# A change to a kernel

A Trainium2 kernel in raw Bass. Each change is traced through the code before it is run; then its result is given, and at the end why.

## The inputs

From the reference program:

~~~python
D_MODEL = 1024
BATCH = 1
SEQ = 256
DEPTH = 2
GRID_W = 64
CTX_LEN = 256
EPS = 1e-6
F_FLOOR = 1e-20
N_MOD = 6
HG_WIDTH = 512
HG_HEADS = 4
HG_DIM = HG_WIDTH // HG_HEADS
CHUNK = 16
SC_WIDTH = 512
SC_HALF = SC_WIDTH // 2
CONV_W = 3
IN_COLS = 5 * HG_WIDTH + 3 * SC_WIDTH
SPLITS = tuple(HG_WIDTH * i for i in range(1, 6)) + (5 * HG_WIDTH + SC_WIDTH, 5 * HG_WIDTH + 2 * SC_WIDTH)
PEER_HEADS = 8
PEER_QDIM = 256
PEER_HALF = PEER_QDIM // 2
N_KEYS = 128
N_EXPERTS = N_KEYS * N_KEYS
PEER_TOPK = 16
PEER_BLOCK = 128
N_MIXERS = 3
N_LAYERS_A = (DEPTH + 2) // N_MIXERS
N_LAYERS_B = (DEPTH + 1) // N_MIXERS
N_LAYERS_C = DEPTH // N_MIXERS
HEAD_DIM = 64
N_HEADS = D_MODEL // (2 * HEAD_DIM)
V_HEAD_DIM = 2 * HEAD_DIM
Q_BLOCK = 128
ROPE_THETA = 10000.0
D_FF = 4 * D_MODEL
HYENA_EMB_DIM = 33
HYENA_FILTER_ORDER = 64
HYENA_SHORT_WIDTH = 3
HYENA_DECAY_TARGET = 1e-2
HYENA_FAST_DECAY_PCT = 0.3
HYENA_SLOW_DECAY_PCT = 1.5
CONV_WIDTH = 31
NORM_EPS = 1e-6
LN_EPS = 1e-5
def setup_inputs(seed=0):
    out = dict(first_inputs(seed))
    for name, value in second_inputs(seed + 1).items():
        if name != "x":
            out[name + "_2"] = value
    return out
def setup_inputs(seed=0):
    import zlib
    import numpy as np
    out = dict(_drawn_inputs(seed))
    spreads = {}
    factors = {'ctx': 15.378,
     'c_ctx': 6.63,
     'norm_mlp_post_2': 2.872,
     'attn_lambda_2': 8.0,
     'attn_subln_2': 21.499,
     'hy_b_in_2': 4.31,
     'hy_b_short_2': 5.367,
     'hy_filt_freq_2': 3.697,
     'hy_b_out_2': 64.0,
     'norm_mix_pre_2': 2.779,
     'norm_mix_post_2': 2.839}
    for name, (base, spread) in spreads.items():
        noise = np.random.default_rng([zlib.crc32(name.encode()), seed]).standard_normal(out[name].shape)
        drawn = base * np.exp(spread * noise) if base else spread * noise
        out[name] = jnp.asarray(drawn.astype(out[name].dtype))
    for name, factor in factors.items():
        out[name] = (out[name] * factor).astype(out[name].dtype)
    return out
~~~

## The kernel

This version passes the check below. Parts that the changes do not touch are left out, as marked.

~~~python
from contextlib import ExitStack
import itertools
import numpy as np
import concourse.bass as bass
from concourse import mybir
from concourse.alu_op_type import AluOpType as ALU
ACT = mybir.ActivationFunctionType
AX = mybir.AxisListType.X
F32 = mybir.dt.float32
F32R = mybir.dt.float32r
U32 = mybir.dt.uint32
U8 = mybir.dt.uint8
P = 128
T = 256
NT = T // P
D = 1024
KT = D // P
CW = 512
GRID_W = 64
HEADS = 4
HW = 512
LEVELS = 8
PH, PK, TOPK = 8, 128, 16
# ... lines 24 to 31 left out
EMB, ORDER = 33, 64
SLOTS = 6
# ... lines 34 to 37 left out
        self.eng, self.sem, self.n = eng, sem, 0
    def do(self, ins):
        self.n += 1
        ins.then_inc(self.sem, 1)
    def settle(self):
        self.eng.wait_ge(self.sem, self.n)
class Linear:
    def __init__(self, src, n, g0, e0, gens, split, m0, count):
        self.src, self.n, self.g0, self.e0, self.gens = src, n, g0, e0, gens
        self.split, self.m0 = split, m0
        self.count = count
def program(nc, A, out):
# ... lines 50 to 56 left out
    def sem(name):
        return ctx.enter_context(nc.semaphore(name))
    with ctx:
        ring = sb("ring", [P, 2, KT, CW])
        xs = sb("xs", [P, NT, D])
        cs = sb("cs", [P, NT, D])
        hA, hB = sb("hA", [P, NT, D]), sb("hB", [P, NT, D])
        hT = sb("hT", [P, KT, T])
        vec = sb("vec", [P, 3, D])
        GAIN, SCALE, SHIFT = range(3)
        GATE = SCALE
# ... lines 68 to 70 left out
        mean_mat = sb("mean_mat", [P, P])
        masks = sb("masks", [P, LEVELS - 1, P], U8)
        iota16 = sb("iota16", [P, TOPK])
        states = sb("states", [P, 2, HEADS, P])
# ... lines 75 to 78 left out
        stat = sb("stat", [P, 16])
        eps = sb("eps", [P, 1])
        ARENA = 27776
        arena = sb("arena", [P, ARENA])
        W_HI = 2 * (FF // P) * T + NT * D
        hT_hi, hT_lo = rounded("hT_hi", [P, KT, T], "hT"), rounded("hT_lo", [P, KT, T], "hB")
# ... lines 85 to 88 left out
        ps = ctx.enter_context(nc.psum_tensor("ps", [P, 8, 512], F32))
# ... lines 90 to 106 left out
        QUARTERS = 4
# ... lines 108 to 113 left out
        ring_done = sem("ring_done")
        bank_free = sem("bank_free")
# ... lines 116 to 121 left out
        vec_full = sem("vec_full")
        vec_used = sem("vec_used")
        normed = sem("normed")
        tr_done = sem("tr_done")
        tr_out = sem("tr_out")
        lev_ready = sem("lev_ready")
        lev_mm = sem("lev_mm")
        scan_ready = sem("scan_ready")
        o_done = sem("o_done")
        o_sq = sem("o_sq")
        o_ms = sem("o_ms")
        o_root = sem("o_root")
        kr_turned = sem("kr_turned")
        kr_out = sem("kr_out")
        st_done = sem("st_done")
        st_out = sem("st_out")
        mix_ready = sem("mix_ready")
        resid = sem("resid")
        subk_in = sem("subk_in")
        score_mm = sem("score_mm")
        score_out = sem("score_out")
# ... lines 143 to 146 left out
        peer_out = sem("peer_out")
        gathers_sent = sem("gathers_sent")
        uv_full = [sem(f"uv_full{s}") for s in range(SLOTS)]
# ... lines 150 to 152 left out
        diag_ready = sem("diag_ready")
# ... lines 154 to 159 stand in the diff
        tab_in = sem("tab_in")
# ... lines 161 to 192 left out
        ms_ready = sem("ms_ready")
        root_ready = sem("root_ready")
# ... lines 195 to 198 left out
        def linear(src, n, gens=None, split=False):
# ... lines 200 to 215 left out
        L_mod, L_in, L_out, L_wq = {}, {}, {}, {}
# ... lines 217 to 255 left out
        rows = {}
# ... lines 257 to 271 left out
        rows["m_0"] = [(GAIN, A["norm_mlp_post"][0]), (GATE, mod(2, X, 5))]
        rows["n_h"] = pre(3, X, A["norm_mix_pre"][1], 0)
# ... lines 274 to 282 stand in the diff
        norm_buf = {s: hB if s in ("n_x0", "p_x0", "n_x1", "n_kv") else hA for s in norm_order}
        norm_no = {s: j for j, s in enumerate(norm_order)}
        turn_no = {s: j for j, s in enumerate(
# ... lines 286 to 290 left out
        resid_no = {s: j for j, s in enumerate(
            ["r_c0", "r_x0", "r_x1", "final", "o_0", "m_0", "o_1", "m_1"])}
        PARTS = 4
        HQ, NQ = PH // PARTS, NSEL // PARTS
        SEGS = [(0, 0, 0, NSEL), (0, 1, 0, NQ), (1, 0, 0, NSEL), (1, 1, 0, NSEL), (0, 1, NQ, NSEL),
# ... lines 296 to 298 left out
        SELS = [(w, t, n, j) for j, (w, t, lo, hi) in enumerate(SEGS) for n in range(lo, hi)]
        SEG_END = list(itertools.accumulate(hi - lo for _, _, lo, hi in SEGS))
        PAIRS = [n // 2 for n in SEG_END]
        FIRST_PAIRS, ALL_PAIRS = PAIRS[4], PAIRS[6]
        def on_pe(j):
            return (j % 2 == 1 and SELS[j][3] not in (3, 6)) or j < 24
        pe_upto = list(itertools.accumulate((on_pe(j) for j in range(len(SELS))), initial=0))
        dve_upto = [j - n for j, n in enumerate(pe_upto)]
# ... lines 307 to 333 left out
        TIMES = {1: Times(4, 8, 10), 3: Times(PAIRS[3], PAIRS[3] + 3, PAIRS[3] + 5)}
# ... lines 335 to 343 left out
        SF, KF, SB, KB, Q, QF, QB, G, CG, BG = [a.take(HEADS, T) for _ in range(10)]
        HV = Q
        OSQ, ORS = SF, SB
        att = a.take(NT, HEADS, T)
        ivN = a.take(NT, HW)
        mixT = hT
        KRN = arena[:, 8 * 1024:10 * 1024].rearrange("p (d s h k) -> p d s h k", d=2, s=NT, h=HEADS)
        assert a.at <= MAIN
        a = Area()
        qrT = a.take(2 * PH, T)
        subk = a.take(2 * PH, PK)
        sc = a.take(2 * PH, PK)
        sc2 = [sc, qrT.rearrange("p j t -> p (j t)")[:, 0:2 * PH * PK].rearrange("p (j k) -> p j k", k=PK)]
# ... lines 357 to 373 left out
        uv = a.take(SLOTS, 2 * D)
# ... lines 375 to 380 stand in the diff
        a = Area()
# ... lines 382 to 462 left out
        def run(*stages):
            for stage in stages:
                for _ in stage:
                    pass
# ... lines 467 to 478 left out
        def _(sp):
# ... lines 480 to 488 left out
            def weights(L):
# ... lines 490 to 493 left out
                else:
# ... lines 495 to 500 stand in the diff
                    sp.dma_start(vec[:, row, :], src.partition_broadcast(P)).then_inc(vec_full, 16)
# ... lines 502 to 512 left out
            def modulation0(lo, hi):
                for L, c in L_mod0[lo:hi]:
                    weights(L)
                    sp.wait_ge(mod_stored[c % 2], 16 * (c // 2 + 1))
                    sp.dma_start(mod_io[0:2, c % 2, :], A["b_mod4"][0, c * CW:(c + 1) * CW].partition_broadcast(2)
                                 ).then_inc(bias_in[c % 2], 16)
            def modulated0(n):
                for s in range(2):
                    sp.wait_ge(mod_stored[s], 16 * (n // 2 + 1))
            def peer_weights(name, p):
                load_rows(name)
                sp.dma_start(subk, A["subkT"][p // 2]).then_inc(subk_in, 16)
                weights(L_wq[p])
            modulation0(0, 6)
            modulated0(4)
# ... lines 528 to 577 left out
        def _(pe):
            pe.sem_inc(ring_done, 2)
            def enter(L, u, i=0, e=None):
                g = L.g0 + u
                if L.split:
                    pe.wait_ge(low_done, i * (2 * QUARTERS) + QUARTERS * (L.m0 + u + 1))
                else:
                    pe.wait_ge(ring_full[g % 2], i * 16 + 16 * L.count[u])
                if e is not None:
                    pe.wait_ge(bank_free, i * 2 + (e + 1))
                return g % 2
# ... lines 589 to 643 left out
            def turn_quarter(src, r, q, bank):
                t, half = q // 2, q % 2
                for j in range(4):
                    k = 4 * half + j
                    mm = pe.transpose(ps[:, bank, j * P:(j + 1) * P], src[:, t, k * P:(k + 1) * P], ident[:, :])
                mm.then_inc(tr_done, 1)
# ... lines 650 to 657 left out
            def turned(name):
                pe.wait_ge(tr_out, 4 * (turn_no[name] + 1))
                if name in parts_of:
                    pe.wait_ge(tr_low, 4 * (low_no[name] + 1))
            def turn_norm(name):
                turn(name, norm_buf[name], normed, lambda t: NT * norm_no[name] + t + 1)
                turned(name)
            def turn_pieces(name, src, ready, value, slot):
                r = turn_no[name]
                for t in range(NT):
                    yield slot + t
                    pe.wait_ge(ready, value(t))
                    for half in range(2):
                        q = 2 * t + half
                        pe.wait_ge(tr_out, 4 * r + max(q - 1, 0))
                        turn_quarter(src, r, q, 4 + half)
                yield slot + NT
# ... lines 675 to 680 stand in the diff
                    for k in range(KT):
                        mm = pe.matmul(ps[0:2, 2 * (L.e0 % 2), :], condS[:, k, 0:2], ring[:, s, k, :],
                                       start=k == 0, stop=k == KT - 1)
                    mm.then_inc(ring_done, 1)
# ... lines 685 to 698 left out
            def attend(m, heads):
                for h in heads:
                    for st in range(NT):
                        mm = pe.matmul(out_of(h), ivN[:, st, h * P:(h + 1) * P], att[:, st, h, :], start=st == 0,
                                       stop=m == 0 and st == NT - 1)
                    if m != 0:
                        pe.matmul(out_of(h), states[:, 0, h, :], QF[:, h, :], start=False, stop=False)
                        mm = pe.matmul(out_of(h), states[:, 1, h, :], QB[:, h, :], start=False, stop=True)
                return mm
            def mean_square(n, bank):
                pe.wait_ge(o_sq, n + 1)
                osq = OSQ.rearrange("p h t -> p (h t)")
# ... lines 711 to 725 stand in the diff
                                           iv[:, st, h * P:(h + 1) * P], start=st == 0, stop=st == NT - 1)
                mm.then_inc(st_done, 1)
                pe.wait_ge(st_out, k + 1)
            def level(base, i):
                pe.wait_ge(lev_ready, base + i + 1)
                for h in range(HEADS):
                    cols = slice(h * P, (h + 1) * P)
# ... lines 733 to 747 left out
            def mixer0():
# ... lines 749 to 768 left out
                for c in range(3, 8):
# ... lines 770 to 772 left out
                    if c < 7:
# ... lines 774 to 785 stand in the diff
                    e = L.e0 + c
# ... lines 787 to 801 left out
            def level_pieces(m):
                times, base = TIMES[m], {1: 9, 3: 18}[m]
                for i in range(LEVELS + 1):
                    yield times.level[i]
                    level(base, i)
# ... lines 807 to 818 left out
            def back_pieces(m):
                at = TIMES[m].tail
                yield at
                pe.wait_ge(scan_ready, 2)
                attend(m, range(2))
                yield at + 1
# ... lines 825 to 833 stand in the diff
                e = L.e0 + c
                s = enter(L, c, 0, e) if b == 0 else (L.g0 + c) % 2
                o = ps[:, 2 * (e % 2) + b // 2, (b % 2) * T:(b % 2 + 1) * T]
                for k in range(KT):
                    mm = pe.matmul(o, ring[:, s, k, b * P:(b + 1) * P], hT[:, k, :], start=k == 0, stop=k == KT - 1)
                if b == 3:
                    mm.then_inc(ring_done, 1)
            def score(p, c):
# ... lines 842 to 850 left out
            def peer_pieces(p, first):
                for c in range(first, 4):
                    for b in range(4):
                        yield WQ[p][c][b]
                        query(p, c, b)
                        if b == 2 and c > first:
                            yield WQ[p][c - 1][3] + 2
                            score(p, c - 1)
                yield WQ[p][3][3] + 2
# ... lines 860 to 869 stand in the diff
                stop = pe_upto[j + 1] == pe_upto[SEG_END[seg]]
                pe.wait_ge(diag_ready, pe_upto[j + 1])
# ... lines 872 to 977 left out
            def early_mods():
                yield 6
# ... lines 980 to 999 stand in the diff
                if c < 2:
# ... lines 1001 to 1021 stand in the diff
            turn_norm("n_q")
            tokens(L_qkv, hT)
            turn("q", qN, heads_in, lambda t: t + 1)
            turn("kx", kxN, heads_in, lambda t: NT + t + 1)
            pe.wait_ge(tr_out, 4 * (turn_no["kx"] + 1))
# ... lines 1027 to 1061 left out
        def _(act):
            st = Steps(act, act_step)
            roots = [0]
            def root(col):
                roots[0] += 1
                act.wait_ge(ms_ready, roots[0])
                act.activation(stat[:, col:col + NT], stat[:, col:col + NT], ACT.Sqrt, bias=eps[:, 0:1]).then_inc(root_ready, 1)
            def turn_norm(name):
                root(0)
                turn_parts(name)
# ... lines 1072 to 1078 left out
            def chunk_there(L, c):
                act.wait_ge(ring_done, L.g0 + c + 3)
# ... lines 1081 to 1087 left out
            def split_high(L, c):
                s = (L.g0 + c) % 2
                for q in range(QUARTERS):
                    ks = slice(q * KT // QUARTERS, (q + 1) * KT // QUARTERS)
                    act.wait_ge(part_full[s][q], 16 * L.count[c])
                    act.activation(w_hi[:, s, ks, :], ring[:, s, ks, :], ACT.Copy).then_inc(high_done, 1)
# ... lines 1094 to 1100 left out
            def turn_parts(name):
                if name in parts_of:
                    split_high(parts_of[name], 0)
                    turn(name, hT_hi)
                    split_high(parts_of[name], 1)
                else:
                    turn(name, hT)
# ... lines 1108 to 1110 left out
            def turn_copy(name, dst, q, bank):
                t, half = q // 2, q % 2
                act.wait_ge(tr_done, 4 * turn_no[name] + q + 1)
                act.activation(dst[:, 4 * half:4 * half + 4, t * P:(t + 1) * P],
                               ps[:, bank, :].rearrange("p (j t) -> p j t", j=4), ACT.Copy).then_inc(tr_out, 1)
# ... lines 1116 to 1150 left out
            def take_chunk(L, c):
# ... lines 1152 to 1155 left out
                else:
                    dst, func = {4: (CG, ACT.Copy), 5: (HV, ACT.Copy), 6: (BG, ACT.Copy), 7: (G, ACT.Silu)}[c]
                    copy_features(L, c, dst, func)
                after(L, c)
            def square_out(n):
                act.wait_ge(o_done, n + 1)
                act.activation(OSQ.rearrange("p h t -> p (h t)"), ps[:, 4:6, :].rearrange("p a b -> p (a b)"),
                               ACT.Square).then_inc(o_sq, 1)
            def root_out(n, bank):
# ... lines 1165 to 1173 stand in the diff
            def mixer0():
                L = L_in[0]
                for c in range(2):
# ... lines 1177 to 1187 stand in the diff
                if m == 1:
# ... lines 1189 to 1197 left out
                        take_chunk(L, c)
# ... lines 1199 to 1214 stand in the diff
                    if c > first:
                        take_score(p, c - 1)
                    query_out(p, c)
                yield WQ[p][3][3] + 3
                take_score(p, 3)
# ... lines 1220 to 1228 stand in the diff
                act.activation(top[:, h, :], top[:, h, :], ACT.Exp).then_inc(gate_exp, 1)
# ... lines 1230 to 1291 left out
            def mlp(i):
# ... lines 1293 to 1308 left out
                for c in range(2, 8):
                    split_high(L, c)
                    if c in (5, 7):
                        b = 0 if c == 5 else 1
                        act.wait_ge(ring_done, L.g0 + 4 * b + 3 + 3)
                        e = L.e0 + b
# ... lines 1315 to 1320 stand in the diff
                for c in range(10, 12):
# ... lines 1322 to 1326 left out
            split_high(L_in[0], 0)
            modulation0(6, 8)
# ... lines 1329 to 1356 stand in the diff
            wall_at(act, 0)
            turn_norm("n_q")
# ... lines 1359 to 1400 left out
        def _(dve):
# ... lines 1402 to 1423 left out
            def squares(src, col, junk):
                for t in range(NT):
                    ins = dve.tensor_tensor_reduce(junk[:, t, :], src[:, t, :], src[:, t, :], 1.0 / D, 0.0, ALU.mult,
                                                   ALU.add, stat[:, col + t:col + t + 1])
                ins.then_inc(ms_ready, 1)
            def inverse(col):
                roots[0] += 1
                dve.wait_ge(root_ready, roots[0])
                st.do(dve.reciprocal(stat[:, col:col + NT], stat[:, col:col + NT]))
                st.settle()
# ... lines 1434 to 1439 stand in the diff
                    ks = slice(q * KT // QUARTERS, (q + 1) * KT // QUARTERS)
# ... lines 1441 to 1448 stand in the diff
                                      ALU.subtract).then_inc(tr_low, 1)
            def turn_parts(name):
                if name in parts_of:
                    split_low(parts_of[name], 0)
                    turn_low(name)
                    split_low(parts_of[name], 1)
# ... lines 1455 to 1484 left out
            def norm(name, src):
                rms(src, 0, norm_buf[name])
                norm_scale(name, src)
                norm_shift(name)
                turn_parts(name)
# ... lines 1490 to 1515 left out
            def gated(name, L, dst, tmp):
                for c in range(2):
                    gated_chunk(name, L, c, tmp)
                residual(name, L, dst, tmp)
# ... lines 1520 to 1628 left out
            def weigh_out(m, n):
                dve.wait_ge(bank_free, L_in[m].e0 + 7 + 3)
                dve.wait_ge(o_root, n + 1)
                st.do(dve.reciprocal(flat(ORS), flat(ORS)))
                st.settle()
                st.do(dve.tensor_tensor(flat(ORS), flat(ORS), flat(G), ALU.mult))
                st.settle()
                dve.tensor_tensor(mixT[:, 0:4, :].rearrange("p h t -> p (h t)"),
                                  ps[:, 4:6, :].rearrange("p a b -> p (a b)"), flat(ORS), ALU.mult).then_inc(mix_ready, 1)
            def mixer0():
# ... lines 1639 to 1643 left out
                for j in range(1, 8):
# ... lines 1645 to 1648 left out
                    scan_update(j - 1, True, lambda ins: ins.then_inc(lev_ready, 1))
# ... lines 1650 to 1652 left out
                conv_centre(0, conv)
# ... lines 1654 to 1662 stand in the diff
                    yield times.evict[d] + 1
# ... lines 1664 to 1682 left out
                yield times.tail + 2
# ... lines 1684 to 1690 stand in the diff
                residual("r_x0", L_out[m], xs, hB)
# ... lines 1692 to 1868 left out
            def early_mods():
# ... lines 1870 to 1875 stand in the diff
                yield from norm_pieces("n_kv", cs, KV)
# ... lines 1877 to 1883 left out
# ... lines 1884 to 1899 stand in the diff
                if lev < LEVELS - 1:
                    scan_update(lev, False, st.do)
# ... lines 1902 to 1911 stand in the diff
            for t in range(NT):
                ins = dve.scalar_tensor_tensor(xs[:, t, :], xs[:, t, :], stat[:, t:t + 1], vec[:, GAIN, :], ALU.mult, ALU.mult)
                if t < NT - 1:
                    st.do(ins)
            ins.then_inc(resid, 1)
            dve.wait_ge(resid, resid_no["final"] + 1)
# ... lines 1918 to 2053 left out
        def _(pool):
# ... lines 2055 to 2057 left out
            for dst, src in consts:
                pool.dma_start(dst, src).then_inc(consts_in, 16)
            for j, (p, t, n, seg) in enumerate(SELS):
# ... lines 2061 to 2063 left out
                if k >= 0 and on_pe(k):
# ... lines 2065 to 2070 stand in the diff
            wall_at(pool, 0)
            for dst, src in att_tabs:
                pool.dma_start(dst, src).then_inc(tab_in, 16)
            wall_at(pool, 1)
            for dst, src in hy_tabs:
                pool.dma_start(dst, src).then_inc(tab_in, 16)
# ... lines 2077 to 2155 left out
~~~

## The check

Each version is built for the chip and then run in the instruction-level simulator with its race detector on. The run must end, and the outputs must be finite and agree with the reference within bounds. A version can fail by a data race, a semaphore race, a deadlock, NaN or inf, wrong values, a read of memory that it has not written, or a refusal by the build. The simulator fills memory that was never written with NaN and refuses most reads of bytes that still belong to an earlier tile.

## Change 1, to the kernel above

~~~diff
--- before.py
+++ after.py
@@ -154,6 +154,10 @@
         dve_added = sem("dve_added")
         pe_added = sem("pe_added")
         sums_taken = sem("sums_taken")
+        tile_mm = sem("tile_mm")
+        query_mm = sem("query_mm")
+        first_query = sem("first_query")
+        alt_full = sem("alt_full")
         held_out = sem("held_out")
         held_in = sem("held_in")
         ctx2_in = sem("ctx2_in")
@@ -274,9 +278,13 @@
         rows["o_1"] = [(GAIN, A["norm_mix_post"][1]), (GATE, mod(3, X, 2)), (SHIFT, A["hy_b_out"])]
         rows["n_m1"] = pre(3, X, A["norm_mlp_pre"][1], 3)
         rows["m_1"] = [(GAIN, A["norm_mlp_post"][1]), (GATE, mod(3, X, 5))]
+        ALT_ROWS = ["p_c0", "p_x1"]
         stage_no, rows_in, total = {}, {}, 0
         for j, (name, rs) in enumerate(rows.items()):
             stage_no[name] = j
+            if name in ALT_ROWS:
+                rows_in[name] = 16 * len(rs) * (ALT_ROWS.index(name) + 1)
+                continue
             total += 16 * len(rs)
             rows_in[name] = total
         norm_order = [s for s in rows if s[0] in "np" and s != "final"]
@@ -375,6 +383,8 @@
         assert a.at >= W_HI + 2 * KT * CW
         ivN1 = uv[:, 0, 0:NT * HW].rearrange("p (t v) -> p t v", t=NT)
         assert MAIN + 2 * 2 * NT * NSEL // 2 + NT * HW <= W_HI
+        alt_rows = {"p_c0": uv[:, 4:6, :].rearrange("p s d -> p (s d)")[:, 0:3 * D].rearrange("p (r d) -> p r d", r=3),
+                    "p_x1": uv[:, 0:2, :].rearrange("p s d -> p (s d)")[:, D:4 * D].rearrange("p (r d) -> p r d", r=3)}
         acc = a.take(D)
         dots = a.take(4)
         coef = a.take(4)
@@ -495,6 +505,14 @@
                     for c in range(L.n):
                         chunk(L, c, 0, c)
             def load_rows(name):
+                if name in ALT_ROWS:
+                    if name == "p_c0":
+                        sp.wait_ge(ring_done, L_in[0].g0 + L_in[0].n + 2)
+                    else:
+                        sp.wait_ge(peer_out, 5)
+                    for row, src in rows[name]:
+                        sp.dma_start(alt_rows[name][:, row, :], src.partition_broadcast(P)).then_inc(alt_full, 16)
+                    return
                 if stage_no[name]:
                     sp.wait_ge(vec_used, stage_no[name])
                 for row, src in rows[name]:
@@ -675,6 +693,14 @@
                 turned(name)
             def turn_norm_pieces(name, slot):
                 yield from turn_pieces(name, norm_buf[name], normed, lambda t: NT * norm_no[name] + t + 1, slot)
+            def turn_tile(name, src, t):
+                r = turn_no[name]
+                pe.wait_ge(normed, NT * norm_no[name] + t + 1)
+                pe.wait_ge(tr_out, 4 * r)
+                for half in range(2):
+                    turn_quarter(src, r, 2 * t + half, 4 + 2 * t + half)
+            def tile_turned(name, t):
+                pe.wait_ge(tr_out, 4 * turn_no[name] + 2 * t + 2)
             def modulation0(lo, hi):
                 for L, c in L_mod0[lo:hi]:
                     s = enter(L, 0, 0, L.e0)
@@ -711,15 +737,57 @@
                 for j in range(2):
                     mm = pe.matmul(ps[:, bank + j, :], mean_mat[:, :], osq[:, j * 512:(j + 1) * 512], start=True, stop=True)
                 mm.then_inc(o_ms, 1)
+            def attend_tile(m, t, bank):
+                ts = slice(t * P, (t + 1) * P)
+                for h in range(HEADS):
+                    o = ps[:, bank, h * P:(h + 1) * P]
+                    for st in range(NT):
+                        mm = pe.matmul(o, ivN[:, st, h * P:(h + 1) * P], att[:, st, h, ts], start=st == 0,
+                                       stop=m == 0 and st == NT - 1)
+                    if m != 0:
+                        pe.matmul(o, states[:, 0, h, :], QF[:, h, ts], start=False, stop=False)
+                        mm = pe.matmul(o, states[:, 1, h, :], QB[:, h, ts], start=False, stop=True)
+                mm.then_inc(o_done, 1)
+            def mean_square_tile(n, t, bank):
+                pe.wait_ge(o_sq, n + 1)
+                pe.matmul(ps[:, bank, :].rearrange("p (h t) -> p h t", h=HEADS), mean_mat[:, :],
+                          OSQ[:, :, t * P:(t + 1) * P], start=True, stop=True).then_inc(o_ms, 1)
+            def out_part(m, c, t, ks, first, last):
+                L = L_out[m]
+                for k in ks:
+                    x = HV[:, k - HEADS] if m == 3 and k >= HEADS else mixT[:, k]
+                    mm = pe.matmul(ps[:, 2 * ((L.e0 + c) % 2) + t, :], x[:, t * P:(t + 1) * P],
+                                   ring[:, (L.g0 + c) % 2, k, :], start=first and k == ks[0], stop=last and k == ks[-1])
+                return mm
+            CONV, SCAN = list(range(HEADS, KT)), list(range(HEADS))
+            def first_queries(p, t):
+                L = L_wq[p]
+                s = enter(L, 0) if t == 0 else L.g0 % 2
+                for b in range(4):
+                    o = ps[:, 2 * (L.e0 % 2) + t, b * P:(b + 1) * P]
+                    for k in range(KT):
+                        mm = pe.matmul(o, ring[:, s, k, b * P:(b + 1) * P], hT[:, k, t * P:(t + 1) * P],
+                                       start=k == 0, stop=k == KT - 1)
+                mm.then_inc(query_mm if t == 0 else ring_done, 1)
+            def first_scores(p, t):
+                if t == 0:
+                    pe.wait_ge(first_query, p // 2 + 1)
+                else:
+                    pe.wait_ge(bank_free, L_wq[p].e0 + 3)
+                pe.wait_ge(subk_in, 16 * (p + 1))
+                for j in range(4):
+                    mm = pe.matmul(ps[:, 4 + t, j * P:(j + 1) * P], qrT[:, j, t * P:(t + 1) * P], subk[:, j, :],
+                                   start=True, stop=True)
+                mm.then_inc(score_mm, 1)
             def make_states(k, iv):
                 for d, src in enumerate((KF, KB)):
                     for st in range(NT):
                         for h in range(HEADS):
                             mm = pe.transpose(ps[:, 4 + 2 * d + st, h * P:(h + 1) * P],
                                               src[:, h, st * P:(st + 1) * P], ident[:, :])
-                mm.then_inc(kr_turned, 1)
-                pe.wait_ge(kr_out, k + 1)
+                    mm.then_inc(kr_turned, 1)
                 for d in range(2):
+                    pe.wait_ge(kr_out, 2 * k + d + 1)
                     for h in range(HEADS):
                         for st in range(NT):
                             mm = pe.matmul(ps[:, 4 + d, h * P:(h + 1) * P], KRN[:, d, st, h, :],
@@ -774,12 +842,29 @@
                         level(0, 2 * (c - 3) + 1)
                 modulation0(8, 9)
                 pe.wait_ge(scan_ready, 1)
-                attend(0, range(HEADS)).then_inc(o_done, 1)
-                mean_square(0, 6)
+                for t in range(NT):
+                    attend_tile(0, t, 4 + t)
+                mean_square_tile(0, 0, 6)
                 modulation0(9, 10)
+                mean_square_tile(1, 1, 7)
                 pe.wait_ge(mix_ready, 1)
-                tokens(L_out[0], mixT)
+                L = L_out[0]
+                for c in range(2):
+                    enter(L, c, 0, L.e0 + c)
+                    out_part(0, c, 0, CONV + SCAN, True, True).then_inc(tile_mm, 1)
+                pe.wait_ge(mix_ready, 2)
+                out_part(0, 0, 1, CONV + SCAN, True, True).then_inc(ring_done, 1)
+                turn_tile("p_c0", hA, 0)
+                out_part(0, 1, 1, CONV + SCAN, True, True).then_inc(ring_done, 1)
+                tile_turned("p_c0", 0)
+                first_queries(0, 0)
+                first_scores(0, 0)
+                pe.wait_ge(score_out, 1)
                 make_states(0, ivN)
+                turn_tile("p_c0", hA, 1)
+                tile_turned("p_c0", 1)
+                first_queries(0, 1)
+                first_scores(0, 1)
             def front_pieces(m):
                 L, times, n = L_in[m], TIMES[m], {1: 1, 3: 2}[m]
                 for c in range(8):
@@ -825,9 +910,9 @@
                 attend(m, range(2, HEADS)).then_inc(o_done, 1)
                 yield at + 3
                 pe.wait_ge(bank_free, L_in[m].e0 + 7 + 3)
-                mean_square(1, 2 * ((L_in[m].e0 + 7) % 2))
+                mean_square(2, 2 * ((L_in[m].e0 + 7) % 2))
                 yield OUT
-                pe.wait_ge(mix_ready, 2)
+                pe.wait_ge(mix_ready, 3)
                 yield from out_pieces(L_out[m], OUT)
             def query(p, c, b):
                 L = L_wq[p]
@@ -860,10 +945,6 @@
                 score(p, 3)
                 yield WQ[p][3][3] + 3
                 pe.wait_ge(score_out, 8 * p + 8)
-            def peer_start(p):
-                for b in range(4):
-                    query(p, 0, b)
-                score(p, 0)
             def add_row(j):
                 w, t, n, seg = SELS[j]
                 start = pe_upto[j] == pe_upto[SEG_END[seg - 1] if seg else 0]
@@ -980,20 +1061,24 @@
                 modulation0(10, 11)
                 yield 7
                 modulation0(11, 12)
+            def context_tile():
+                yield FIRST_PAIRS - 1
+                pe.wait_ge(scan_ready, 3)
+                turn_tile("n_c1", hA, 0)
             pe.wait_ge(cond_ready, 1)
             modulation0(0, 8)
             pe.wait_ge(consts_in, 16 * N_CONSTS)
             turn_norm("n_c0")
             mixer0()
-            turn_norm("p_c0")
-            peer_start(0)
             weave(0, FIRST_PAIRS, segment,
                   itertools.chain(peer_pieces(0, 1), early_mods(), turn_norm_pieces("n_x0", TIMES[1].turn), front_pieces(1)),
                   level_pieces(1),
                   itertools.chain(back_pieces(1), turn_norm_pieces("p_x0", POST + 3), peer_pieces(1, 0),
                                   modulation(1), modulation(2), filters(),
-                                  turn_norm_pieces("n_x1", TIMES[3].turn), front_pieces(3)), level_pieces(3))
-            turn_norm("n_c1")
+                                  turn_norm_pieces("n_x1", TIMES[3].turn), front_pieces(3)), level_pieces(3),
+                  context_tile())
+            turn_tile("n_c1", hA, 1)
+            turned("n_c1")
             for c in range(3):
                 e = L_in[2].e0 + c
                 s = enter(L_in[2], c, 0, e)
@@ -1001,21 +1086,31 @@
                     split_features_chunk(s, e)
                 else:
                     split_tokens_chunk(s, e, (hT_hi, hT_lo), 0, True, True)
+            for c in range(2):
+                enter(L_out[3], c, 0, L_out[3].e0 + c)
+                out_part(3, c, 0, CONV, True, False)
             pe.wait_ge(scan_ready, 4)
             make_states(1, ivN1)
-            attend(3, range(HEADS)).then_inc(o_done, 1)
-            mean_square(2, 6)
-            pe.wait_ge(mix_ready, 3)
+            for t in range(NT):
+                attend_tile(3, t, 6 + t)
+            for t in range(NT):
+                mean_square_tile(3 + t, t, 4 + t)
             for c in range(2):
-                e = L_out[3].e0 + c
-                s = enter(L_out[3], c, 0, e)
-                for t in range(NT):
-                    for k in range(KT):
-                        x = mixT[:, k, t * P:(t + 1) * P] if k < HEADS else HV[:, k - HEADS, t * P:(t + 1) * P]
-                        mm = pe.matmul(ps[:, 2 * (e % 2) + t, :], x, ring[:, s, k, :], start=k == 0, stop=k == KT - 1)
-                mm.then_inc(ring_done, 1)
-            turn_norm("p_x1")
-            peer_start(2)
+                out_part(3, c, 1, CONV, True, False)
+            pe.wait_ge(mix_ready, 4)
+            for c in range(2):
+                out_part(3, c, 0, SCAN, False, True).then_inc(tile_mm, 1)
+            pe.wait_ge(mix_ready, 5)
+            for c in range(2):
+                out_part(3, c, 1, SCAN, False, True).then_inc(ring_done, 1)
+            turn_tile("p_x1", hA, 0)
+            tile_turned("p_x1", 0)
+            first_queries(2, 0)
+            first_scores(2, 0)
+            turn_tile("p_x1", hA, 1)
+            tile_turned("p_x1", 1)
+            first_queries(2, 1)
+            first_scores(2, 1)
             weave(FIRST_PAIRS, ALL_PAIRS, segment,
                   itertools.chain(peer_pieces(2, 1), modulation(3), turn_norm_pieces("n_kv", KV + 3), kv_pieces()))
             wall_at(pe, 0)
@@ -1165,9 +1260,35 @@
                 act.wait_ge(o_ms, n + 1)
                 act.activation(ORS.rearrange("p h t -> p (h t)"), ps[:, bank:bank + 2, :].rearrange("p a b -> p (a b)"),
                                ACT.Sqrt, bias=eps[:, 0:1]).then_inc(o_root, 1)
+            def square_tile(n, t, bank):
+                act.wait_ge(o_done, n + 1)
+                act.activation(OSQ[:, :, t * P:(t + 1) * P], ps[:, bank, :].rearrange("p (h t) -> p h t", h=HEADS),
+                               ACT.Square).then_inc(o_sq, 1)
+            def root_tile_out(n, t, bank):
+                act.wait_ge(o_ms, n + 1)
+                act.activation(ORS[:, :, t * P:(t + 1) * P], ps[:, bank, :].rearrange("p (h t) -> p h t", h=HEADS),
+                               ACT.Sqrt, bias=eps[:, 0:1]).then_inc(o_root, 1)
+            def root_tile(t):
+                roots[0] += 1
+                act.wait_ge(ms_ready, roots[0])
+                act.activation(stat[:, t:t + 1], stat[:, t:t + 1], ACT.Sqrt, bias=eps[:, 0:1]).then_inc(root_ready, 1)
+            def turn_tile(name, t):
+                root_tile(t)
+                for half in range(2):
+                    turn_copy(name, hT, 2 * t + half, 4 + 2 * t + half)
+            def first_queries(p, t):
+                L = L_wq[p]
+                if t == 0:
+                    act.wait_ge(query_mm, p // 2 + 1)
+                else:
+                    chunk_there(L, 0)
+                act.activation(qrT[:, 0:4, t * P:(t + 1) * P], ps[:, 2 * (L.e0 % 2) + t, :].rearrange("p (b t) -> p b t", b=4),
+                               ACT.Copy).then_inc(first_query if t == 0 else bank_free, 1)
             def take_states(k):
-                act.wait_ge(kr_turned, k + 1)
-                act.activation(KRN.rearrange("p d s h k -> p (d s) (h k)"), ps[:, 4:8, :], ACT.Copy).then_inc(kr_out, 1)
+                for d in range(2):
+                    act.wait_ge(kr_turned, 2 * k + d + 1)
+                    act.activation(KRN[:, d].rearrange("p s h k -> p s (h k)"), ps[:, 4 + 2 * d:6 + 2 * d, :],
+                                   ACT.Copy).then_inc(kr_out, 1)
                 act.wait_ge(st_done, k + 1)
                 act.activation(states[:, :, :, :].rearrange("p d h v -> p d (h v)"), ps[:, 4:6, :],
                                ACT.Copy).then_inc(st_out, 1)
@@ -1177,11 +1298,21 @@
                     forget(L, c)
                 for c in range(2, 8):
                     take_chunk(L, c)
+                act.activation(stat[:, 15:16], eps[:, 0:1], ACT.Sqrt)
+                for t in range(NT):
+                    square_tile(t, t, 4 + t)
                 modulation0(8, 9)
-                square_out(0)
-                root_out(0, 6)
+                root_tile_out(0, 0, 6)
                 modulation0(9, 10)
+                root_tile_out(1, 1, 7)
+                turn_tile("p_c0", 0)
+                first_queries(0, 0)
+                take_score_tile(0, 0)
+                pick_exp((0, 0, 0))
                 take_states(0)
+                turn_tile("p_c0", 1)
+                first_queries(0, 1)
+                take_score_tile(0, 1)
             def front_pieces(m):
                 L, times = L_in[m], TIMES[m]
                 yield times.evict[0]
@@ -1199,16 +1330,18 @@
             def back_pieces(m):
                 at = TIMES[m].tail
                 yield at + 2
-                square_out(1)
+                square_out(2)
                 yield at + 4
-                root_out(1, 2 * ((L_in[m].e0 + 7) % 2))
+                root_out(2, 2 * ((L_in[m].e0 + 7) % 2))
             def query_out(p, c):
                 copy_features(L_wq[p], c, qrT[:, 4 * c:4 * c + 4, :])
+            def take_score_tile(p, t, c=0):
+                act.wait_ge(score_mm, 8 * p + 2 * c + t + 1)
+                act.activation(sc2[t][:, 4 * c:4 * c + 4, :].rearrange("p j k -> p (j k)"), ps[:, 4 + t, :],
+                               ACT.Copy).then_inc(score_out, 1)
             def take_score(p, c):
                 for t in range(NT):
-                    act.wait_ge(score_mm, 8 * p + 2 * c + t + 1)
-                    act.activation(sc2[t][:, 4 * c:4 * c + 4, :].rearrange("p j k -> p (j k)"), ps[:, 4 + t, :],
-                                   ACT.Copy).then_inc(score_out, 1)
+                    take_score_tile(p, t, c)
             def peer_pieces(p, first):
                 for c in range(first, 4):
                     yield WQ[p][c][3] + 1
@@ -1220,9 +1353,6 @@
                 if p == 0:
                     act.wait_ge(score_out, 8)
                     act.dma_start(held, sc2[1][:, 2 * HQ:, :]).then_inc(held_out, 16)
-            def peer_start(p):
-                query_out(p, 0)
-                take_score(p, 0)
             def pick_exp(k):
                 h = slice(k[2] * HQ, (k[2] + 1) * HQ)
                 act.wait_ge(gate_sub, pick_no[k] + 1)
@@ -1315,6 +1445,12 @@
                         act.activation(yM[:, :, b * CW:(b + 1) * CW], ps[:, 2 * (e % 2):2 * (e % 2) + 2, :],
                                        ACT.Copy).then_inc(bank_free, 1)
                 root(2)
+            def context_tile():
+                yield FIRST_PAIRS - 3
+                root_tile(0)
+                yield FIRST_PAIRS
+                for half in range(2):
+                    turn_copy("n_c1", hT_hi, half, 4 + half)
             act.wait_ge(lam_sums, 1)
             act.activation(lb[:, :, :, :], lb[:, :, :, :], ACT.Exp).then_inc(lam_exps, 1)
             def early_mods():
@@ -1329,28 +1465,37 @@
             turn("n_c0", hT_hi)
             split_high(L_in[0], 1)
             mixer0()
-            turn_norm("p_c0")
-            peer_start(0)
-            pick_exp((0, 0, 0))
             weave(0, FIRST_PAIRS, segment, peer_pieces(0, 1), pick_pieces(PICK_ORDER[1:5]),
                   itertools.chain(early_mods(), gate_piece(0, 12), gate_piece(1, PAIRS[1] + 2), gate_piece(2, PAIRS[3] + 2)),
                   norm_pieces("n_x0", TIMES[1].norm, TIMES[1].turn), front_pieces(1), back_pieces(1),
                   itertools.chain(norm_pieces("p_x0", POST), peer_pieces(1, 0)),
                   pick_pieces(PICK_ORDER[5:13]), reload_piece(), pick_pieces(PICK_ORDER[13:16]),
                   itertools.chain(modulation(1), modulation(2), filter_pieces(), norm_pieces("n_x1", TIMES[3].norm)),
-                  front_pieces(3))
-            root(0)
-            turn_parts("n_c1")
+                  front_pieces(3), context_tile())
             L = L_in[2]
+            act.wait_ge(pe_added, pe_upto[SEG_END[4]])
+            act.wait_ge(dve_added, dve_upto[SEG_END[4]])
+            split_high(L, 0)
+            root_tile(1)
+            split_high(L, 1)
+            for half in range(2):
+                turn_copy("n_c1", hT_hi, 2 + half, 6 + half)
             forget(L, 0)
             forget(L, 1)
+            act.activation(stat[:, 15:16], eps[:, 0:1], ACT.Sqrt)
             copy_tokens(L, 2, ivN1)
             take_states(1)
-            square_out(2)
-            root_out(2, 6)
-            turn_norm("p_x1")
-            peer_start(2)
+            for t in range(NT):
+                square_tile(3 + t, t, 6 + t)
+            for t in range(NT):
+                root_tile_out(3 + t, t, 4 + t)
+            turn_tile("p_x1", 0)
+            first_queries(2, 0)
+            take_score_tile(2, 0)
             pick_exp((2, 0, 0))
+            turn_tile("p_x1", 1)
+            first_queries(2, 1)
+            take_score_tile(2, 1)
             weave(FIRST_PAIRS, ALL_PAIRS, segment, peer_pieces(2, 1), gate_piece(3, FIRST_PAIRS), pick_pieces(PICK_ORDER[17:]), modulation(3),
                   norm_pieces("n_kv", KV), kv_pieces())
             root(0)
@@ -1434,6 +1579,69 @@
             def rms(src, col, junk):
                 squares(src, col, junk)
                 inverse(col)
+            def squares_tile(src, t, junk):
+                dve.tensor_tensor_reduce(junk[:, t, :], src[:, t, :], src[:, t, :], 1.0 / D, 0.0, ALU.mult, ALU.add,
+                                         stat[:, t:t + 1]).then_inc(ms_ready, 1)
+            def inverse_tile(t):
+                roots[0] += 1
+                dve.wait_ge(root_ready, roots[0])
+                st.do(dve.reciprocal(stat[:, t:t + 1], stat[:, t:t + 1]))
+                st.settle()
+            def norm_rows(v):
+                st.do(dve.scalar_tensor_tensor(v[:, SCALE, :], v[:, SCALE, :], 1.0, v[:, GAIN, :], ALU.add, ALU.mult))
+                st.settle()
+            def norm_tile(name, src, t, v):
+                hN = norm_buf[name]
+                inverse_tile(t)
+                st.do(dve.scalar_tensor_tensor(hN[:, t, :], src[:, t, :], stat[:, t:t + 1], v[:, SCALE, :], ALU.mult, ALU.mult))
+                st.settle()
+                dve.tensor_tensor(hN[:, t, :], hN[:, t, :], v[:, SHIFT, :], ALU.add).then_inc(normed, 1)
+            def rows_done(name):
+                dve.wait_ge(normed, NT * (norm_no[name] + 1))
+                dve.sem_inc(vec_used, 1)
+            def gated_tile(name, L, dst, tmp, t, done):
+                dve.wait_ge(vec_full, rows_in[name])
+                for c in range(2):
+                    e, cols = L.e0 + c, slice(c * CW, (c + 1) * CW)
+                    if t == 0:
+                        dve.wait_ge(tile_mm, done + c + 1)
+                    else:
+                        dve.wait_ge(ring_done, L.g0 + c + 3)
+                    ins = dve.tensor_tensor(tmp[:, t, cols], ps[:, 2 * (e % 2) + t, :], vec[:, GATE, cols], ALU.mult)
+                    if t == 0:
+                        st.do(ins)
+                    else:
+                        ins.then_inc(bank_free, 1)
+                if t == 0:
+                    st.settle()
+                    st.do(dve.tensor_tensor(dst[:, t, :], dst[:, t, :], tmp[:, t, :], ALU.add))
+                    st.settle()
+                else:
+                    dve.wait_ge(bank_free, L.e0 + 2 + 2)
+                    dve.tensor_tensor(dst[:, t, :], dst[:, t, :], tmp[:, t, :], ALU.add).then_inc(resid, 1)
+                    dve.wait_ge(resid, resid_no[name] + 1)
+                    dve.sem_inc(vec_used, 1)
+            def weigh_tile(n, t, bank):
+                ts = slice(t * P, (t + 1) * P)
+                dve.wait_ge(o_root, n + 1)
+                st.do(dve.reciprocal(ORS[:, :, ts], ORS[:, :, ts]))
+                st.settle()
+                st.do(dve.tensor_tensor(ORS[:, :, ts], ORS[:, :, ts], G[:, :, ts], ALU.mult))
+                st.settle()
+                dve.tensor_tensor(mixT[:, 0:4, ts], ps[:, bank, :].rearrange("p (h t) -> p h t", h=HEADS), ORS[:, :, ts],
+                                  ALU.mult).then_inc(mix_ready, 1)
+            def peer_entry(name, gate, p, dst, done):
+                L, v = L_out[{0: 0, 2: 3}[p]], alt_rows[name]
+                dve.wait_ge(alt_full, rows_in[name])
+                norm_rows(v)
+                gated_tile(gate, L, dst, hA, 0, done)
+                squares_tile(dst, 0, hA)
+                norm_tile(name, dst, 0, v)
+                run(pick((p, 0, 0)))
+                gated_tile(gate, L, dst, hA, 1, done)
+                squares_tile(dst, 1, hA)
+                norm_tile(name, dst, 1, v)
+                rows_done(name)
             def split_low(L, c):
                 s = (L.g0 + c) % 2
                 for q in range(QUARTERS):
@@ -1441,8 +1649,8 @@
                     dve.wait_ge(high_done, QUARTERS * (L.m0 + c) + q + 1)
                     dve.tensor_tensor(w_lo[:, s, ks, :], ring[:, s, ks, :], w_hi[:, s, ks, :].bitcast(F32),
                                       ALU.subtract).then_inc(low_done, 1)
-            def turn_low(name):
-                for q in range(4):
+            def turn_low(name, quarters=range(4)):
+                for q in quarters:
                     to = (slice(None), slice(4 * (q % 2), 4 * (q % 2) + 4), slice(q // 2 * P, (q // 2 + 1) * P))
                     dve.wait_ge(tr_out, 4 * turn_no[name] + q + 1)
                     dve.tensor_tensor(hT_lo[to], ps[:, 4 + q, :].rearrange("p (j t) -> p j t", j=4), hT_hi[to].bitcast(F32),
@@ -1654,9 +1862,11 @@
                 conv_sides(0, conv)
                 conv_gate(conv)
                 modulation0(8, 9)
-                weigh_out(0, 0)
+                dve.wait_ge(bank_free, L.e0 + 7 + 3)
+                weigh_tile(0, 0, 4)
                 modulation0(9, 10)
-                gated("r_c0", L_out[0], cs, hA)
+                weigh_tile(1, 1, 5)
+                peer_entry("p_c0", "r_c0", 0, cs, 0)
             def front_pieces(m):
                 times, base, conv = TIMES[m], {1: 9, 3: 18}[m], {1: mixT[:, 4:8, :], 3: HV}[m]
                 for d in range(2):
@@ -1684,7 +1894,7 @@
                 conv_gate(conv)
             def back_pieces(m):
                 yield TIMES[m].tail + 5
-                weigh_out(m, 1)
+                weigh_out(m, 2)
                 for c in range(2):
                     yield OUT + 2 * c + 2
                     gated_chunk("r_x0", L_out[m], c, hB)
@@ -1870,6 +2080,13 @@
                 for c in range(10, 12):
                     yield c - 1
                     modulation0(c, c + 1)
+            def context_tile():
+                yield FIRST_PAIRS - 4
+                dve.wait_ge(vec_full, rows_in["n_c1"])
+                squares_tile(cs, 0, hA)
+                yield FIRST_PAIRS - 3
+                norm_rows(vec)
+                norm_tile("n_c1", cs, 0, vec)
             def context_pieces():
                 yield KV
                 dve.wait_ge(ctx2_in, 16)
@@ -1884,16 +2101,20 @@
             modulation0(6, 8)
             turn_parts("n_c0")
             mixer0()
-            norm("p_c0", cs)
-            run(pick((0, 0, 0)))
             weave(0, FIRST_PAIRS, segment, pick_pieces(PICK_ORDER[1:5]), early_mods(),
                   norm_pieces("n_x0", xs, TIMES[1].norm), front_pieces(1),
                   itertools.chain(back_pieces(1), norm_pieces("p_x0", xs, POST)),
                   pick_pieces(PICK_ORDER[5:16]),
                   itertools.chain(modulation(1), modulation(2), filter_pieces(), norm_pieces("n_x1", xs, TIMES[3].norm)),
-                  front_pieces(3))
-            norm("n_c1", cs)
+                  front_pieces(3), context_tile())
             L = L_in[2]
+            squares_tile(cs, 1, hA)
+            turn_low("n_c1", (0, 1))
+            norm_tile("n_c1", cs, 1, vec)
+            rows_done("n_c1")
+            split_low(L, 0)
+            turn_low("n_c1", (2, 3))
+            split_low(L, 1)
             for d in range(2):
                 forget(2, d)
             for lev in range(LEVELS):
@@ -1902,10 +2123,9 @@
                     st.settle()
                 else:
                     scan_update(lev, False, lambda ins: ins.then_inc(scan_ready, 1))
-            weigh_out(3, 2)
-            gated("r_x1", L_out[3], xs, hA)
-            norm("p_x1", xs)
-            run(pick((2, 0, 0)))
+            for t in range(NT):
+                weigh_tile(3 + t, t, 6 + t)
+            peer_entry("p_x1", "r_x1", 2, xs, 2)
             weave(FIRST_PAIRS, ALL_PAIRS, segment, pick_pieces(PICK_ORDER[17:]), modulation(3), context_pieces())
             rms(xs, 0, hA)
             dve.wait_ge(vec_full, rows_in["final"])
@@ -2065,6 +2285,10 @@
                     pool.wait_ge(pe_added, pe_upto[k + 1])
                 elif k >= 0:
                     pool.wait_ge(dve_added, dve_upto[k + 1])
+                if j == 4:
+                    pool.wait_ge(vec_used, stage_no["p_c0"] + 1)
+                if j == SEG_END[4] + (-SEG_END[4]) % SLOTS:
+                    pool.wait_ge(vec_used, stage_no["p_x1"] + 1)
                 pool.sem_inc(gathers_sent, 1)
                 at = bass.IndirectOffsetOnAxis(ap=eidx[:, p % 2, t, n:n + 1], axis=0)
                 pool.indirect_dma_start(uv[:, j % SLOTS, :], None, A["peer_uv"], at).then_inc(uv_full[j % SLOTS], 16)
~~~

### Trace

1. Hunks in order.
   - New semaphores `tile_mm`, `query_mm`, `first_query`, `alt_full`.
   - `rows_in` counts `p_c0` and `p_x1` separately, for `alt_full`.
   - `alt_rows` views: `uv` slots 4,5 for `p_c0`; the upper half of slot 0 plus slot 1 for `p_x1`.
   - SP `load_rows`: new early branch for the two names.
   - PE: `turn_tile`, `attend_tile`, `mean_square_tile`, `out_part`, `first_queries`, `first_scores`. `make_states` is split by direction. mixer0, the tail of mixer 3 and `n_c1` go by tile. `mix_ready`, `o_done`, `o_sq` and `o_ms` are renumbered.
   - ACT: matching tile evictions, `root_tile`, `take_states` in halves.
   - DVE: `norm_tile`, `gated_tile`, `weigh_tile`, `peer_entry`, `context_tile`.
   - Pool: two waits on `vec_used`, at j == 4 and at the first slot-0 gather past `SEG_END[4]`.

2. `alt_rows` against the gathers. NSEL is taken as 128 (PH times TOPK) and NQ as 32, so SEG_END runs 128, 160, 288, 416, 512. 512 % 6 = 2, so the second pool wait sits at j = 516, slot 0. Gathers 512..515 use slots 2..5, and 517 (slot 1) follows on the queue. `p_x1` occupies only slots 0 and 1, above `ivN1` (floats 0..1023 of slot 0). SP waits `peer_out` 5, the end of five segments. For `p_c0`, gathers 0..3 use slots 0..3, and j = 4 waits for `rows_done`. DVE needs no gather to get there. This closes.

3. Row counts. Each name has three rows: 48 for `p_c0`, 96 for `p_x1`. The 48 cannot be met by the later rows before the first have landed: SP reaches `p_x1` only after `peer_out` 5, whose work comes after `peer_entry("p_c0")`. `vec_used` still gets one increment per stage: from `gated_tile` at t = 1, then from `rows_done`. This closes.

4. PSUM banks in mixer0.
   - `attend_tile` uses banks 4 and 5; the mean squares use 6 and 7. `weigh_tile` reads 4 and 5. `turn_tile` t = 0 writes 4 and 5 only after `normed`, which DVE posts after both weighings.
   - `first_scores` t = 0 uses bank 4; `pe.wait_ge(score_out, 1)` precedes the state transposes.
   - State matmul d = 0 writes bank 4 after `kr_out` 1 (banks 4,5 copied); d = 1 writes bank 5 after `kr_out` 2. `st_out` then precedes the scores in bank 5, and t = 1 transposes use 6 and 7, already copied.
   - `first_queries` enters without a `bank_free` wait. If `L_wq[0]` follows the two `L_out[0]` chunks, its bank is the one DVE drained in `gated_tile`, before the `normed` behind `tile_turned`.

5. Is `hT`, which is also `mixT`, overwritten too soon? ACT's tile-0 copy writes columns 0..127 after the transposes, which PE issues after both t = 0 `out_part` calls. The t = 1 `out_part` of chunk 1 reads columns 128..255. Tile 1 is turned after it. The Trainium skill's TensorE page says matmuls start and complete in program order, so this closes.

6. Open accumulations in mixer 3. `out_part(3, c, 0, CONV, True, False)` leaves groups open in banks 0 and 2 (t = 0), later 1 and 3 (t = 1). Each bank has one 512-column group, and `SCAN` continues it with start False. No other start touches those banks before the stops. The conv product in `HV` was written by DVE before its `normed` increments for `n_c1`, which PE has waited for. This closes.

7. Which waits went with the old `load_rows` path? The old code reached `sp.wait_ge(vec_used, stage_no[name])`, so for `p_c0` and `p_x1` SP stood still until the gated residual was complete. The new branch returns before that line. Its caller is unchanged:
   `load_rows(name)`
   `sp.dma_start(subk, A["subkT"][p // 2]).then_inc(subk_in, 16)`
   The `subk` DMA has no wait of its own, so it now inherits only the early condition. What does `subk` overlay?

8. Addresses. The mixer area takes ten [HEADS, T] buffers of 1024 floats: SF 0, KF 1024, SB 2048, KB 3072, Q 4096, QF 5120, QB 6144, G 7168, CG 8192, BG 9216. `KRN = arena[:, 8 * 1024:10 * 1024]` fits an origin of 0. The peer area takes `qrT` = 16 * 256 = 4096 floats (0..4095), then `subk` = 16 * 128 = 2048 floats: 4096..6143. That is exactly Q (hence `HV`) and QF.

9. First use, p = 0. SP waits `ring_done` for all of `L_in[0]`. DVE may still be reading `HV` for the convolution. However, `p_c0` rows need modulation chunks 6..9 from DRAM, so a store wait for chunk 9 must precede them. DVE adds chunk 9 after `conv_gate`. The placement of that wait is left out. Mixer 0's `attend_tile` reads neither QF nor states. `make_states(0, ivN)` reads KF and KB (1024.. and 3072..), while `first_queries(0, 0)` has written only SF's 0..1023. No failure is shown here.

10. Does the earlier pick collide with KRN? `take_states(0)` writes 8192..10239 while DVE may finish `pick((0, 0, 0))`. The pick's temporaries are in omitted lines, so this stays open.

11. Second use, p = 2. `sp.wait_ge(peer_out, 5)` is satisfied when segment 4 ends, which is the end of the first weave. Earlier on SP, the `r_x1` rows wait for `n_c1` to release `vec`. Chunk 1 of `L_out[3]` waits for the ring slot of `L_in[2]` chunk 2. Both are met before PE runs
    `pe.matmul(o, states[:, 1, h, :], QB[:, h, ts], ...)` and `pe.matmul(o, states[:, 0, h, :], QF[:, h, ts], ...)`, and before
    `out_part(3, c, 1, CONV, True, False)`, which reads `HV[:, k - HEADS]`.
    PE still has `scan_ready` 4 to wait for, which comes after all eight DVE scan levels, then the states with their ACT copies. SP waits for none of these.

12. Can a data dependence hold SP back as in step 9? The `p_x1` rows come from modulation finished in the first weave, and `subkT` is an input. Neither depends on mixer 3's attention. `subk_in` orders only the later score matmul. `ring_done` from `L_out[3]` would gate `weights(L_wq[2])`, but that call stands after the `subk` DMA. The SP sequence between mixer 3 and `peer_weights` is omitted; the old version needed no extra wait there, and no hunk adds one.

13. Consequence. The DMA writes 4096..6143 while PE reads QF in `attend_tile(3, ...)` and HV in the conv parts. The Trainium skill's DMA page makes the completion semaphore the ordering a kernel author has, and PE's reads are not ordered against this write. Values would be wrong too, but the unordered write is reported first.

14. Remaining: `context_tile` puts its roots at FIRST_PAIRS-3 on ACT, and DVE squares one pair earlier. `tr_out` for `n_c1` t = 0 needs no later DVE step. ACT's wait for both `pe_added` and `dve_added` keeps `split_high` off live slots. No circular wait appears.

15. Ranking. The `subk` load in step 11 is first: it lost the `vec_used` wait and overlays live mixer operands. The possible KRN overlap in step 10 is weaker and unseen. The forecast is a data race on `subk` against QF and HV.

Verdict before the run: it fails with a data race (chance of passing: 17 in 100).

### Result

The version failed with a data race.

~~~text
RaceCondition: Single-core race (core 0)
WRITE(arena) without proper synchronization with prior op READ(arena) which is PE instruction #3152, but this WRITE is only synchronized with PE instructions through #3151. The current op is SDMA packets on HWDGE queue of SP (qSPDynamicHW) engines 0,1,2,3,4,5,6,7,8,9,10,11,12,13,14,15 (#180 on engine 0).
Prior Instruction I-4449 :  PE Matmult wait:S[bank_free]>=76 out=[dt.float32@ps_set+1024:[[4096, 128], [1, 512]]] in=[dt.float32@ring_set+6144:[[8192, 128], [1, 512]], dt.float32@arena_set+4096:[[27776, 128], [1, 128]]] start_tensor_calc=True stop_tensor_calc=False tile_size=(128, 128) tile_position=(0, 0) 
Current Instruction I-407 :  SP DMACopy out=[dt.float32@arena_set+4096:[[27776, 128], [1, 2048]]] in=[dt.float32@in_subkT_set+262144:[[2048, 128], [1, 2048]]] queue=qSPDynamicHW mode=Copy oob_is_err=True cce_op=AluOpType.bypass single_packet=False ant_dge_precooked=True  update:S[subk_in]+=16
~~~

## Trying a fix

Step 11 found this: SP I-407 writes `subk` at arena 4096..6143 while PE I-4449, the first CONV matmul of chunk 1, reads `HV` at 4096. SP needs PE's last read of `HV` and QF; `tile_mm` comes after it and keeps `alt_rows` early.

~~~diff
--- before.py
+++ after.py
@@ -540,4 +540,6 @@
             def peer_weights(name, p):
                 load_rows(name)
+                if name in ALT_ROWS:
+                    sp.wait_ge(tile_mm, 2 * (p // 2 + 1))
                 sp.dma_start(subk, A["subkT"][p // 2]).then_inc(subk_in, 16)
                 weights(L_wq[p])
~~~

`tile_mm` reaches 4 only after `attend_tile(3, ...)` and all four CONV parts, and 2 after the tile-0 output of mixer 0. Neither count needs `subk` or `L_wq`, and both come before the `vec_used` count that SP formerly awaited here, so a new deadlock is unlikely. All increments come from PE in order. The remaining risk is a second race in the unseen end of the run. Chance of passing: 85 in 100.

The patched version passed the check.

The run confirms that the race is gone and no second fault shows; the patched version was not run on a chip. The wait cures the fault and leaves the `alt_rows` loads early. It waits slightly longer than the hazard in mixer 3 needs: count 3 already follows every `HV` and QF read of mixer 3, and 4 adds the SCAN part of chunk 1. The wait for 2 at p = 0 was not tested alone. The try's "first CONV matmul of chunk 1" is likely that of chunk 0, for tile 0: the message has SP synchronized through #3151, right before this matmul, and no `ring_done` increment stands between the CONV parts of the two chunks.

## Why change 1 failed

The Trainium skill's DMA page says that DMA engines do not wait on semaphores: any wait happens on the issuing sequencer, before dispatch. So a DMA is ordered after another engine's reads only by a wait that stands before it on its issuer. Before the change, `sp.wait_ge(vec_used, stage_no[name])` in `load_rows` protected the `subk` load of `peer_weights`, because it held SP until the gated residual was done. The early return skipped it.

A `tile_mm` increment can replace it. For p = 2 it comes from a SCAN matmul issued after every `attend_tile` and every CONV part. Matmuls complete in program order, as step 5 states.

A chip is exposed too in the failing version: nothing in the code orders the DMA after these reads. The failing version was not run on a chip, and its simulation reported the race, so the wrong values that step 13 expects were not shown.

The trace in hindsight. The forecast was right. Steps 7, 8 and 11 decided it: the lost wait, the overlay at 4096..6143, and the reads by PE. The message confirms p = 2 and `HV`; the QF reads of steps 11 and 13 are likely but not named by it.

Steps 9, 10 and 12 rested on left-out lines. The failing run got past the p = 0 load without a report, and the patched version also orders that load, by `tile_mm` 2. For step 10, the patched version keeps `KRN` at 8192 and its run reported no race with the pick, though the addresses of the pick's temporaries stay unseen.

To carry over. When a helper gains an early return that skips a semaphore wait, list the DMAs and other instructions that its callers issue afterwards on that queue, and check each destination against the buffers that overlay it and their last readers.
